# A change to a kernel

A Trainium2 kernel in raw Bass. Each change is traced through the code before it is run; then its result is given, and at the end why.

## The inputs

From the reference program:

~~~python
D_MODEL = 1024
BATCH = 1
SEQ = 256
DEPTH = 1
DEC_BATCH = 8
DEC_SEQ = 1
PAST_LEN = 1024
PAGE_SIZE = 128
H_A = 8
DH_A = 64
Q_BLOCK = 128
FORGET_BIAS = 7.0
H_B = 4
DK_B = 64
DV_B = 128
GLA_RANK = 16
GLA_TAU = 16.0
GLA_CHUNK = 64
N_EXPERTS = 32
TOP_K = 4
D_FF = 1024
SWIGLU_LIMIT = 7.0
SWIGLU_ALPHA = 1.702
MOE_BLOCK = 128
RMS_EPS = 1e-6
W_A = H_A * DH_A
WK_B = H_B * DK_B
WV_B = H_B * DV_B
IN_SIZES = (W_A, W_A, W_A, H_A, WK_B, WK_B, WV_B, WV_B, GLA_RANK, D_MODEL, D_MODEL)
D_IN = sum(IN_SIZES)
kernel_name = "fox_gla_parallel_moe_adaln_step"
_drawn_inputs = setup_inputs
def setup_inputs(seed: int = 0) -> dict:
    key = jax.random.key(seed)
    ks = jax.random.split(key, 40)
    n_pages = PAST_LEN // PAGE_SIZE
    n_phys = (DEC_BATCH * n_pages * 5) // 4
    f32 = jnp.float32
    def nrm(k, shape, scale):
        return jax.random.normal(k, shape, f32) * scale
    L = DEPTH
    d = D_MODEL
    inputs = {
        "x_prompt": nrm(ks[0], (BATCH, SEQ, d), 1.0),
        "x_sample": nrm(ks[1], (DEC_BATCH, DEC_SEQ, d), 1.0),
        "c_prompt": nrm(ks[2], (BATCH, d), 1.0),
        "c_sample": nrm(ks[3], (DEC_BATCH, d), 1.0),
        "cache_k": nrm(ks[4], (L, n_phys, PAGE_SIZE, H_A, DH_A), 1.0),
        "cache_v": nrm(ks[5], (L, n_phys, PAGE_SIZE, H_A, DH_A), 1.0),
        "cache_logf": jax.nn.log_sigmoid(FORGET_BIAS + nrm(ks[6], (L, n_phys, PAGE_SIZE, H_A), 1.0)),
        "state_gla": nrm(ks[7], (L, DEC_BATCH, H_B, DK_B, DV_B), 0.5),
        "page_table": jax.random.permutation(ks[8], n_phys)[:DEC_BATCH * n_pages]
                          .reshape(DEC_BATCH, n_pages).astype(jnp.int32),
        "g_mix": 1.0 + nrm(ks[9], (L, d), 0.01),
        "g_ffn": 1.0 + nrm(ks[10], (L, d), 0.01),
        "g_final": 1.0 + nrm(ks[11], (d,), 0.01),
        "w_ada": nrm(ks[12], (L, d, 6 * d), 0.5 * d ** -0.5),
        "b_ada": nrm(ks[13], (L, 6 * d), 0.01),
        "w_in": nrm(ks[14], (L, d, D_IN), d ** -0.5),
        "b_f": FORGET_BIAS + nrm(ks[15], (L, H_A), 0.5),
        "w_alpha": nrm(ks[16], (L, GLA_RANK, WK_B), GLA_RANK ** -0.5),
        "b_alpha": nrm(ks[17], (L, WK_B), 0.5),
        "g_gla": 1.0 + nrm(ks[18], (L, WV_B), 0.01),
        "w_branch": nrm(ks[19], (L, W_A + WV_B, d), W_A ** -0.5),
        "w_o": nrm(ks[20], (L, d, d), d ** -0.5),
        "w_router": nrm(ks[21], (L, d, N_EXPERTS), d ** -0.5),
        "b_router": nrm(ks[22], (L, N_EXPERTS), 0.01),
        "w_gu": nrm(ks[23], (L, N_EXPERTS, d, 2 * D_FF), d ** -0.5),
        "b_gu": nrm(ks[24], (L, N_EXPERTS, 2 * D_FF), 0.01),
        "w_d": nrm(ks[25], (L, N_EXPERTS, D_FF, d), D_FF ** -0.5),
        "b_d": nrm(ks[26], (L, N_EXPERTS, d), 0.01),
    }
    return inputs
def setup_inputs(seed=0):
    import zlib
    import numpy as np
    out = dict(_drawn_inputs(seed))
    spreads = {}
    factors = {'cache_k': 6.706,
     'cache_v': 5.467,
     'cache_logf': 200.0,
     'g_mix': 3.969,
     'g_ffn': 13.88,
     'g_final': 187.055,
     'g_gla': 30.05,
     'b_router': 24.821,
     'b_gu': 100.561,
     'b_d': 200.0}
    for name, (base, spread) in spreads.items():
        noise = np.random.default_rng([zlib.crc32(name.encode()), seed]).standard_normal(out[name].shape)
        drawn = base * np.exp(spread * noise) if base else spread * noise
        out[name] = __import__('jax').numpy.asarray(drawn.astype(out[name].dtype))
    for name, factor in factors.items():
        out[name] = (out[name] * factor).astype(out[name].dtype)
    return out
~~~

## The kernel

This version passes the check below. Parts that the changes do not touch are left out, as marked.

~~~python
from contextlib import ExitStack
import concourse.bass as bass
import numpy as np
from concourse import mybir
F32 = mybir.dt.float32
I32 = mybir.dt.int32
U32 = mybir.dt.uint32
ALU = mybir.AluOpType
ACT = mybir.ActivationFunctionType
AX_X = mybir.AxisListType.X
P = 128
D = 1024
# ... lines 13 to 23 left out
CAP = 64
PCAP = CAP - NS
# ... lines 26 to 29 left out
MAX_ROUNDS = -(-TP // PCAP)
# ... lines 31 to 35 left out
EXP_CLAMP = 80.0
QA, KA, VA, FA = 0, 512, 1024, 1536
QB, KB, VB = 1544, 1800, 2056
RB, ALR, GA, GB = 2568, 3080, 3096, 4120
TOK_TILES = [(0, 128), (128, 128), (256, 8)]
RING = ("ada0:0 ada1:1 qa:4 ada2:2 ada3:3 ka:5 K0:0 va:1 K1:2 fqk:3 K2:4 K3:0 vb:5 K4:2 rb:1 K5:4 K6:3 ga0:0 K7:5 "
        "ga1:2 ada4:4 ada5:1 ada6:3 V0:0 V1:5 V2:4 V3:1 state:3 gb0:0 V4:5 V5:4 V6:1 V7:2 ada7:5 gb1:4 ada8:1 ada9:2 "
        "ada10:3 ada11:5 wb0:0 wb1:1 wo0:2 wo1:3")
ITEMS = [pair.split(":")[0] for pair in RING.split()]
SLOT_OF = {pair.split(":")[0]: int(pair.split(":")[1]) for pair in RING.split()}
WIN = {"qa": (QA, 512), "ka": (KA, 512), "va": (VA, 512), "fqk": (QB, 512), "vb": (VB, 512),
       "rb": (RB, 512), "ga0": (GA, 512), "ga1": (GA + 512, 512), "gb0": (GB, 512), "gb1": (GB + 512, 512)}
SLOTS = 6
PLACES = 8
SLOT = 512 * KT
H2_BANKS = (0, 1, 7, 5)
LAST = ["gb1", "ada11", "wb0", "wb1", "wo0", "wo1"]
# ... lines 53 to 58 stand in the diff
            "b_alpha": (76, 2)}
N_VEC = 78
N_SMALL = 800
def decoder_step(nc, x_prompt, x_sample, c_prompt, c_sample, cache_k, cache_v, cache_logf, state_gla,
                 page_table, g_mix, g_ffn, g_final, w_ada, b_ada, w_in, b_f, w_alpha, b_alpha, g_gla,
                 w_branch, w_o, w_router, b_router, w_gu, b_gu, w_d, b_d,
                 y_prompt, y_sample, k_prompt, v_prompt, logf_prompt, gla_prompt,
                 k_sample, v_sample, logf_sample, gla_sample):
    with ExitStack() as ctx:
        def sb(name, shape, dt=F32):
            return ctx.enter_context(nc.sbuf_tensor(name, shape, dt))
        def sem(name):
            return ctx.enter_context(nc.semaphore(name))
        ps = ctx.enter_context(nc.psum_tensor("ps", [P, 8, 512], F32))
        ring = sb("ring", [P, SLOTS, SLOT])
        early = sb("early", [P, 2 * D + SLOT])
        zone = sb("zone", [P, 8656 + SLOT])
# ... lines 76 to 78 left out
        before = sb("before", [P, P])
        after = sb("after", [P, P])
        keep_s_le_t = sb("keep_s_le_t", [P, CH])
        slots_iota = sb("slots_iota", [P, PCAP])
# ... lines 83 to 87 left out
        modT = sb("modT", [P, 48, 9])
        gain1 = sb("gain1", [P, KT, 9])
        gain2 = sb("gain2", [P, KT, 9])
# ... lines 91 to 110 left out
        ALLP = slice(0, P)
        tok = part(early, ALLP, 0, 3, D)
# ... lines 113 to 130 left out
        past_lf = tok[:, 0, 0:512].rearrange("p (a j) -> p a j", j=PAGES)
        past_suffix = tok[:, 0, 512:1024].rearrange("p (a j) -> p a j", j=PAGES)
# ... lines 133 to 146 left out
        q_first = tok[:, :, :].rearrange("p a (b c) -> p (a b) c", c=WA)
# ... lines 148 to 152 left out
        kd_tok = tok[:, 0, 0:512].rearrange("p (i c k) -> p i c k", i=2, c=NCH)
        stack = tok[:, 1:3, :].rearrange("p a b -> p (a b)").rearrange("p (c h v) -> p c h v", c=NCH, h=HB)
# ... lines 155 to 164 left out
        xg = part(zone, ALLP, 2112, KT, 4, CAP)
# ... lines 166 to 170 left out
        b_gu_rows = part(zone, ALLP, 6208, 512)
        pick = part(zone, ALLP, 6720, 2, 4, PCAP)
        put = part(zone, ALLP, 7168, 3, 4, CAP)
        putT = part(zone, ALLP, 7936, 2, T)
        place = part(zone, ALLP, 8464, 3, NE)
        gates = part(zone, ALLP, 8560, 3, NE)
        w_r = part(attn_flat, ALLP, 0, KT, NE)
        b_d_sb = k_flat[0:NE, 0:D]
        gatesT = k_flat[0:NE, D:D + T]
        logitsT = gatesT
        sq_zone = part(zone, ALLP, 2112, 4, T)
        hidT = oT[:, :, :].rearrange("p a b -> p (a b)")[:, 0:KT * P].rearrange("p (k c) -> p k c", c=P)
        ye_tok = [v_tok[:, :, :].rearrange("p a b -> p (a b)"), gla_S[:, :, :, :].rearrange("p a b c -> p (a b c)")]
        oT_flat = oT[:, :, :].rearrange("p a b -> p (a b)")
        spare = {6: [[(gate_hid, 0, 2 * FF)], [(ye_tok[0], 0, FF), (ye_tok[1], FF, FF)]],
                 7: [[(zone, 0, 2 * FF)], [(oT_flat, 0, FF), (spare_1024, FF, FF)]]}
        def columns_in(homes, c):
# ... lines 188 to 193 stand in the diff
        def tiny(rows, *dims):
            off = at[0]
            at[0] += int(np.prod(dims))
            assert at[0] <= N_SMALL, at[0]
            return part(small, slice(0, rows), off, *dims)
        row_max = tiny(P, 16)
        row_sum = tiny(P, 16)
        ob_rms = row_sum[:, 0:12]
        row_inv = tiny(P, 16)
        b_last = tiny(P, 2 * NCH)
        la_new = tiny(P, 2, NS)
        qb_new = tiny(P, 2, NS, 2)
        s_new = tiny(P, HA, NS)
        f_diag = tiny(NS, HA, NS)
        f_new = tiny(P, HA, NS)
        dec_max = tiny(P, HA * NS)
# ... lines 210 to 254 left out
        vector_full, vector_free = sem("vector_full"), sem("vector_free")
# ... lines 256 to 262 left out
        def sig(name):
            if name not in named:
                named[name] = sem("s_" + name)
            return named[name]
        v_index, a_index, q_index = {}, {}, {}
# ... lines 268 to 310 left out
        def _(pe):
            def vector_bank(ahead=0):
                n = len(v_index) + ahead
                if n >= 3:
                    pe.wait_ge(vector_free, n - 2)
                return ps[:, 2 + n % 3, :]
            def vector_filled(ins, name):
                ins.then_inc(vector_full, 1)
                v_index[name] = len(v_index) + 1
# ... lines 320 to 327 left out
            def from_vector(name):
                pe.wait_ge(vector_free, v_index[name])
# ... lines 330 to 341 left out
            def turn_tokens(ks):
                for k in ks:
                    bank = vector_bank()
                    for t, (t0, tn) in enumerate(TOK_TILES):
                        ins = transpose(bank[:, t0:t0 + tn], tok[0:tn, t, feature_columns(k)])
# ... lines 347 to 391 left out
            def turn_modulation(n):
# ... lines 393 to 396 left out
                vector_filled(ins, f"modT{n}")
# ... lines 398 to 441 left out
            mod_flat = modT[:, :, :].rearrange("p a b -> p (a b)")
# ... lines 443 to 605 left out
            for s in range(11):
# ... lines 607 to 623 left out
                elif s in (1, 3, 4):
                    modulate(4, ps[:, 7, :], [{1: 0, 3: 1, 4: 2}[s]])
                elif s in (5, 7, 8):
# ... lines 627 to 737 left out
            def branch_tile(n, m):
# ... lines 739 to 743 left out
                if m == KT - 1:
                    freed[f"wb{n}"] = (vector_full, len(v_index))
            arrived(pe, "wb0")
            pe.wait_ge(sig("oT"), 1)
            for m in range(KT):
# ... lines 749 to 751 left out
                if m == 4:
# ... lines 753 to 755 left out
                    for k in range(KT):
                        rows = slice(NE * (k % 4), NE * (k % 4) + NE)
                        ins = pe.matmul(bank[rows, 0:9], w_r[:, k, :], modT[:, 24 + k, 0:9],
# ... lines 759 to 792 left out
            for m in range(KT):
# ... lines 794 to 799 left out
                    ins = pe.matmul(bank[:, 0:T], wo[m // 4][:, k, feature_columns(m % 4)], hT[:, k, :],
                                    start=(k == 0), stop=(k == KT - 1))
                vector_filled(ins, f"out{m}")
                if m % 4 == 3:
                    freed[f"wo{m // 4}"] = (vector_full, len(v_index))
                if m == 5:
                    raw_logits(range(4))
            raw_logits(range(4, KT - 1))
            pe.wait_ge(sig("sq_sum"), 1)
            token_squares(sq_sum, False)
            raw_logits(range(KT - 1, KT)).then_inc(routed("raw_full")[0], 1)
            pe.wait_ge(sig("x1_sq"), KT)
            token_squares(sq_zone[:, (KT - 1) % 4, :], True).then_inc(routed("x1_sums")[0], 1)
            pe.wait_ge(*routed("raw_taken"))
            for t, (t0, tn) in enumerate(TOK_TILES):
                ins = pe.matmul(ps[0:tn, 6, t * NE:(t + 1) * NE], raw_parts[:, t0:t0 + tn], row_in_32,
                                start=True, stop=True)
# ... lines 817 to 823 stand in the diff
                    ins = transpose(ps[:, H2_BANKS[n], k * P:(k + 1) * P], xT[:, 4 * g + k, t * P:(t + 1) * P])
                ins.then_inc(sig("h2_full"), 1)
            def gate_bias(par, banks):
                for c in banks:
                    for j in range(2):
                        rows = slice(NE * c, NE * c + NE)
# ... lines 830 to 850 stand in the diff
                pe.wait_ge(sig("read"), q * 10 + 3)
                for t, (t0, tn) in enumerate(TOK_TILES):
                    ins = transpose(ps[0:NE, 6, t0:t0 + tn], gates[0:tn, t, :])
                ins.then_inc(sig("bias_filled"), 1)
                pe.wait_ge(sig("bias_taken"), 1)
                for m in range(KT):
                    if m >= 2:
                        pe.wait_ge(sig("bias_taken"), m)
                    elif m == 1:
                        pe.wait_ge(sig("read"), q * 10 + 4)
                    pe.matmul(ps[:, 6 + m % 2, 0:T], b_d_sb[:, feature_columns(m)], gatesT,
                              start=True, stop=True).then_inc(sig("bias_filled"), 1)
                for g in range(2):
                    pe.wait_ge(sig("bias_taken"), KT + g)
                    for k in range(4):
                        n = VEC_ROWS["g_final"][0] + 4 * g + k
                        ins = pe.matmul(ps[:, 6 + g, feature_columns(k)], vecT[:, n:n + 1].to_broadcast([P, P]),
                                        ident[:, :], start=True, stop=True)
                    ins.then_inc(sig("bias_filled"), 1)
            def gather(q, cold):
                pe.wait_ge(sig("pick_ready"), q + 1)
                for i in range(KT // 2):
                    if i >= 2:
                        pe.wait_ge(sig("read"), q * 10 + (i - 1))
                    elif not cold:
                        pe.wait_ge(sig("read"), q * 10 + (i - 1))
                    bank = ps[:, 6 + i % 2, :]
                    for kk in range(2):
                        k = 2 * i + kk
                        for t in range(2):
                            ins = pe.matmul(bank[:, kk * 4 * PCAP:(kk + 1) * 4 * PCAP], tok[:, t, k * P:(k + 1) * P],
# ... lines 882 to 901 stand in the diff
                return places[slot]
            def gate_up(q, par, edge, cold, gone, half_by_half=False, between=None, by_tile=False, in_halves=False, units=False):
                n = q * 2 + par
                if not cold:
                    if par == 0:
                        pe.wait_ge(sig("rows_ready"), q + 1)
                    pe.wait_ge(sig("up_clipped" if half_by_half else "hid_ready"), n)
                    gate_bias(par, range(4))
                for k in range(KT):
                    order = (0, 2, 1, 3) if in_halves and k == KT - 1 else range(4)
                    in_spare = cold and edge and k >= KT - SPARES
                    if cold and edge and k == KT - SPARES:
                        pe.wait_ge(sig("spares_landed"), 16 * sum(len(h) for i in range(KT - SPARES, KT) for h in spare[i]))
                    if by_tile and not in_spare:
                        w = expert_slot("gu", k, q, par, edge, gone)[:, 0:2 * 2 * FF].rearrange("p (j c) -> p j c", j=2)
                    elif units and k == KT - 2:
                        pe.wait_ge(sig("units_landed"), 16 * sum(len(homes) for homes in unit.values()))
# ... lines 919 to 926 stand in the diff
                        for j in range(2):
                            cols = slice(c * 512, (c + 1) * 512)
                            if in_spare:
                                rows = columns_in(spare[k][j], c)
                            elif units and (j, k) in unit:
                                rows = columns_in(unit[j, k], c)
                            else:
                                rows = w[:, j, cols] if by_tile else w_two[j][:, k % 2, cols]
                            ins = pe.matmul(ps[64 * j:64 * j + CAP, c, :], xg[:, k, 2 * par + j, :], rows,
                                            start=False, stop=(k == KT - 1), skip_group_check=True)
                            if not by_tile and k % 2 == 1 and c == 3:
                                ins.then_inc(sig("spares_used" if units and (j, k) in unit else "slots_used"), 1)
                        if in_halves and k == KT - 1 and c == 2:
# ... lines 940 to 945 stand in the diff
                return slice((k // 4) * 4 * P + k % 4, (k // 4 + 1) * 4 * P, 4)
            def turn_last_hidden(rnd, q, n):
                if n < 3:
                    pe.wait_ge(sig("hid_half"), rnd * 3 + (n + 1))
                else:
                    pe.wait_ge(sig("hid_ready"), q * 2 + 2)
                if n < 2:
                    pe.wait_ge(sig("half_added"), rnd * 2 * KT + (KT + 7 + n))
                for k in range(2):
                    c0 = (n // 2) * 2 * P + k * P
                    ins = transpose(ps[:, 6 + n % 2, c0:c0 + P], hid[:, n * 2 * P + k:(n + 1) * 2 * P:2])
                ins.then_inc(sig("hid_turned" if n < 2 else "filled"), 1)
            def keep_busy(bank, n):
                for _ in range(n):
                    pe.matmul(ps[:, bank, 0:P], ones[:, :], ones[:, :], start=True, stop=True, skip_group_check=True)
            def turn_hidden(q, par, first, last_rnd=None, after_bias=False):
                pe.wait_ge(sig("hid_ready"), q * 2 + (par + 1))
                for g in range(2):
                    if last_rnd is not None:
                        pe.wait_ge(sig("half_added"), last_rnd * 2 * KT + (7 + g))
                    if par == 0 or first:
                        pe.wait_ge(sig("read"), q * 10 + (3 + 2 * par + g))
# ... lines 968 to 973 left out
                    ins.then_inc(sig("filled"), 1)
            def turn_put(q, last=False):
                pe.wait_ge(sig("put_ready"), q + 1)
                for par in range(2):
                    if last:
                        pe.wait_ge(sig("added"), q * KT + (par - 1 + KT))
                    else:
                        pe.wait_ge(sig("read"), q * 10 + (7 + par))
# ... lines 982 to 984 left out
                    ins.then_inc(sig("filled"), 1)
            def down(q, par, edge, cold, gone, rnd=0, in_rows=False):
                n = q * 2 + par
                if not cold:
                    pe.wait_ge(sig("ye_ready"), n)
                for k in range(KT):
# ... lines 991 to 993 left out
                    elif in_rows and kk % 2 == 0:
                        pe.wait_ge(sig("read"), q * 10 + (9 + kk // 2))
                    elif kk == 0:
                        pe.wait_ge(sig("read"), q * 10 + (5 + 2 * par + s))
# ... lines 998 to 1004 left out
                    elif in_rows or kk == 0:
# ... lines 1006 to 1016 left out
            def early_half(rnd, q):
                pe.wait_ge(sig("ye_ready"), (q - 1) * 2 + 1)
                for m in range(KT):
                    if m >= 2:
                        pe.wait_ge(sig("half_added"), rnd * 2 * KT + (m - 1))
                    else:
                        pe.wait_ge(sig("read"), q * 10 + (3 + m))
                    pe.matmul(ps[:, 6 + m % 2, 0:T], ye_tok[0][:, feature_columns(m)], putT[:, 0, :],
                              start=True, stop=True).then_inc(sig("half_summed"), 1)
            def half_products(rnd, q, blocks):
                for m in blocks:
                    if m >= 2:
                        pe.wait_ge(sig("half_added"), rnd * 2 * KT + (KT + m - 1))
                    else:
                        pe.wait_ge(sig("ye_ready"), q * 2 + 1)
                        pe.wait_ge(sig("read"), q * 10 + (7 + m))
                        if m == 0:
                            pe.wait_ge(sig("read"), q * 10 + 8)
# ... lines 1035 to 1055 left out
            def last_quad(rnd, q):
                def between(s):
                    if s == 0:
                        turn_put(q, True)
                    elif s == 1:
                        half_products(rnd, q, range(6))
                    elif s == 2:
# ... lines 1063 to 1079 left out
                for t in range(2):
                    final_turns(rnd, q, t)
                final_samples(rnd)
            def combine(q, pars=(0, 1)):
                pe.wait_ge(sig("ye_ready"), q * 2 + 2)
                pe.wait_ge(sig("read"), q * 10 + 10)
                for m in range(KT):
                    if m >= 2:
                        pe.wait_ge(sig("added"), q * KT + (KT + m - 1))
                    else:
                        pe.wait_ge(sig("read"), q * 10 + (15 + m))
                    for par in pars:
                        ins = pe.matmul(ps[:, 6 + m % 2, 0:T], ye_tok[par][:, feature_columns(m)], putT[:, par, :],
                                        start=(par == pars[0]), stop=(par == 1))
                    ins.then_inc(sig("summed"), 1)
            def quad(q, first, cold, gone, bias=False, units=False):
                if bias:
# ... lines 1097 to 1104 stand in the diff
                    down(q - 1, 1, False, False, gone)
                    turn_hidden(q, 0, first, after_bias=bias)
                    combine(q - 1)
                    gate_up(q, 1, False, False, gone)
                down(q, 0, False, cold, gone)
                turn_hidden(q, 1, first)
                turn_put(q)
                gather(q + 1, False)
            def one_round(rnd):
                q = rnd * QUADS
                cold = isinstance(rnd, int)
                if not cold:
                    pe.wait_ge(sig("added"), q * KT + KT)
# ... lines 1118 to 1124 stand in the diff
                quad(q, True, cold, gone)
                with pe.Fori(1, UNIT_QUAD) as i:
                    quad(q + i, False, False, gone)
                quad(q + UNIT_QUAD, False, False, GONE, units=cold)
                quad(q + BIAS_QUAD, False, False, GONE, bias=cold)
# ... lines 1130 to 1136 stand in the diff
            with pe.If(rounds > 1):
                with pe.Fori(1, rounds) as rnd:
                    one_round(rnd)
        @block.scalar
        def _(act):
            def dma(out, in_, name):
                act.dma_start(out, in_).then_inc(sig(name), 16)
            def row(vec, n, width=P):
                return vec[0].rearrange("(r p) -> r p", p=width)[0:n, :]
            dma(c_rows[0:1, :], c_prompt, "c_rows")
            dma(c_rows[1:9, :], c_sample, "c_rows")
            vectors = {"b_ada": b_ada, "g_mix": g_mix, "g_ffn": g_ffn, "g_gla": g_gla, "b_alpha": b_alpha}
            for name, (r0, n) in VEC_ROWS.items():
                if r0 >= 72:
                    dma(plain_rows[r0 - 72:r0 - 72 + n, :], row(vectors[name], n), "vec_rows")
                    continue
                src = row(vectors[name], n // 2, 2 * P) if name != "g_final" else g_final.rearrange("(r p) -> r p", p=2 * P)
# ... lines 1154 to 1161 left out
            def copy_out(dst, name, rows=P, cols=T, func=ACT.Copy, scale=1.0):
# ... lines 1163 to 1166 left out
                nc.scalar.activation(dst, src, func, scale=scale).then_inc(scalar_free, 1)
            def log1p_exp(x, ready, done):
# ... lines 1169 to 1171 left out
                nc.scalar.activation(x, x, ACT.Ln, bias=1.0).then_inc(sig(done), 1)
# ... lines 1173 to 1176 left out
            for t, (t0, tn) in enumerate(TOK_TILES):
                if t:
                    act.wait_ge(sig("ssq"), t)
                nc.scalar.activation(junk[0:tn, :], tok[0:tn, t, :], ACT.Square,
# ... lines 1181 to 1183 left out
            def take_rows(n, bank_no):
                act.wait_ge(sig(f"mod{n}_full"), 1)
                if n:
                    act.wait_ge(vector_full, v_index["o_past1" if n == 1 else "modT1"])
# ... lines 1188 to 1194 left out
            for k in range(1, KT, 2):
                nc.scalar.activation(hT[:, k, 0:TP], hT[:, k, 0:TP], ACT.Copy,
                                     scale=gain1[:, k, 0:1]).then_inc(sig("h_odd"), 1)
            for i in range(3):
                copy_out(qT[:, i, :], f"q{i}", scale=SCALE)
            take_half_rows(1)
            copy_out(qT[:, 3, :], "q3", scale=SCALE)
            act.wait_ge(vector_free, v_index["shift1"])
            for k in range(1, KT, 2):
                nc.scalar.activation(hT[:, k, 0:TP], hT[:, k, 0:TP], ACT.Identity, bias=modT[:, k, 0:1])\
                    .then_inc(sig("h_odd"), 1)
            copy_out(mod_rows, "q_shift_rows", cols=WA, scale=SCALE)
# ... lines 1207 to 1222 left out
            copy_out(qbT[:, 0, :], "qb0", scale=DK ** -0.5)
            token_rows("k", 0)
            copy_out(qbT[:, 1, :], "qb1", scale=DK ** -0.5)
# ... lines 1226 to 1237 left out
            nc.scalar.activation(e_k.rearrange("p a b -> p (a b)"), d, ACT.Exp, scale=-1.0)\
# ... lines 1239 to 1246 left out
            def head_exp(h):
                act.wait_ge(sig("neg_max"), h + 1)
                sc = attn[:, h % 2, :]
                nc.scalar.activation(sc[:, 0:P], sc[:, 0:P], ACT.Exp, bias=row_max[:, 2 * h:2 * h + 1],
                                     accum_out=row_sum[:, 2 * h:2 * h + 1])
                nc.scalar.activation(sc[:, P:3 * P], sc[:, P:3 * P], ACT.Exp,
                                     bias=row_max[:, 2 * h + 1:2 * h + 2],
                                     accum_out=row_sum[:, 2 * h + 1:2 * h + 2]).then_inc(sig("exps"), 1)
            def head_turned(h):
                if h >= 2 and h % 2 == 0:
                    act.wait_ge(sig("pv_even"), h // 2)
                if h >= 2 and h % 2 == 1:
                    act.wait_ge(vector_full, v_index[f"o{h // 2 - 1}"])
# ... lines 1260 to 1300 left out
            act.wait_ge(vector_free, v_index["ob1"])
            nc.scalar.activation(ob_sq[:, 0:8, :], ob_tok, ACT.Square).then_inc(sig("ob_squares_root"), 1)
            take_gates(1)
            act.wait_ge(sig("new_rows_taken"), 1)
            nc.scalar.activation(ob_sq[:, 8:12, :], new_rows, ACT.Square).then_inc(sig("ob_squares_root"), 1)
            act.wait_ge(sig("ob_var_scaled"), 1)
            nc.scalar.activation(ob_rms, ob_rms, ACT.Sqrt).then_inc(sig("ob_squares_root"), 1)
            take_gates(1)
            take_rows(1, 7)
            take_gates(4)
            take_rows(2, 7)
            def squares(x_ready, sq_ready):
                for k in range(KT):
                    act.wait_ge(sig(x_ready), k + 1)
                    nc.scalar.activation(sq_zone[:, k % 4, :], xT[:, k, :], ACT.Square).then_inc(sig(sq_ready), 1)
            squares("x1", "x1_sq")
            act.wait_ge(*routed("x1_var"))
# ... lines 1318 to 1324 stand in the diff
            act.wait_ge(*routed("top_shift"))
            nc.scalar.activation(logits, logits, ACT.Exp).then_inc(sig("top_exp"), 1)
            def take_gathered(q):
                for i in range(KT // 2):
                    act.wait_ge(sig("filled"), q * 10 + (i + 1))
                    for kk in range(2):
                        k = 2 * i + kk
                        ins = nc.scalar.activation(
                            xg[:, k, :, 0:PCAP],
# ... lines 1334 to 1349 stand in the diff
                nc.scalar.activation(out, gate, ACT.Sigmoid, scale=ALPHA).then_inc(sig("sig_ready"), 1)
            def take_last_hidden(rnd, q, n):
                if n < 2:
                    act.wait_ge(sig("hid_turned"), rnd * 2 + (n + 1))
                else:
                    act.wait_ge(sig("filled"), q * 10 + (7 + n))
                c0 = (n // 2) * 2 * P
                nc.scalar.activation(hidT[:, 2 * n:2 * n + 2, :].rearrange("p a b -> p (a b)"),
                                     ps[:, 6 + n % 2, c0:c0 + 2 * P], ACT.Copy).then_inc(sig("hid_taken" if n < 2 else "read"), 1)
            def last_sigmoid(rnd, q, n):
                cols = slice(n * 2 * P, (n + 1) * 2 * P)
                if n < 3:
                    act.wait_ge(sig("gate_half"), rnd * 3 + (n + 1))
                else:
                    act.wait_ge(sig("gate_ready"), q * 2 + 2)
                nc.scalar.activation(sig_ps[:, cols], hid[:, cols], ACT.Sigmoid, scale=ALPHA)\
                    .then_inc(sig("sig_half" if n < 3 else "sig_ready"), 1)
            def take_hidden(q, par):
                for g in range(2):
                    act.wait_ge(sig("filled"), q * 10 + (5 + 2 * par + g))
                    nc.scalar.activation(hidT[:, 4 * g:4 * g + 4, :].rearrange("p a b -> p (a b)"), ps[:, 6 + g, :],
                                         ACT.Copy).then_inc(sig("read"), 1)
            def take_put(q, last=False):
                for par in range(2):
                    act.wait_ge(sig("filled"), q * 10 + ((7 if last else 9) + par))
                    nc.scalar.activation(putT[:, par, :], ps[:, 6 + par, 0:T], ACT.Copy).then_inc(sig("read"), 1)
# ... lines 1376 to 1380 left out
            def finish(rnd, q):
# ... lines 1382 to 1386 left out
                for t in range(2):
# ... lines 1388 to 1391 left out
                    nc.scalar.activation(x2_inv[:, t:t + 1], x2_ss[:, t:t + 1], ACT.Sqrt,
                                         bias=eps_col[:, 0:1], scale=1.0 / D).then_inc(sig("x2_roots"), 1)
                act.wait_ge(sig("x2_turned"), rnd * 3 + 3)
                nc.scalar.activation(x2_inv[0:NS, 2:3], ps[0:NS, 6, 0:1], ACT.Sqrt,
                                     bias=eps_col[0:NS, 0:1], scale=1.0 / D).then_inc(sig("x2_roots"), 1)
                act.wait_ge(sig("x2_samples"), rnd * 3 + 3)
                nc.scalar.activation(tok[0:NS, 2, :], ps[0:NS, 4:6, :].rearrange("p a b -> p (a b)"), ACT.Copy,
                                     scale=x2_inv[0:NS, 2:3]).then_inc(sig("y_samples"), 1)
# ... lines 1400 to 1406 left out
                take_last_hidden(rnd, q, 0)
                last_sigmoid(rnd, q, 1)
                last_sigmoid(rnd, q, 2)
                take_last_hidden(rnd, q, 1)
                last_sigmoid(rnd, q, 3)
                take_last_hidden(rnd, q, 2)
                take_last_hidden(rnd, q, 3)
            def quad(q, first, gone, cold=False):
                sigmoid(q, 0, apart=cold)
                if not first:
                    take_output(q - 1, 1, gone)
                take_hidden(q, 0)
                sigmoid(q, 1)
                take_output(q, 0, gone)
                take_hidden(q, 1)
                take_put(q)
                take_gathered(q + 1)
# ... lines 1424 to 1431 stand in the diff
                quad(q, True, gone, cold=isinstance(rnd, int))
                with act.Fori(1, UNIT_QUAD) as i:
                    quad(q + i, False, gone)
                with act.Fori(UNIT_QUAD, QUADS - 1) as i:
                    quad(q + i, False, GONE)
                last_quad(rnd, q + (QUADS - 1))
                finish(rnd, q + (QUADS - 1))
            act.wait_ge(sig("gla_stored"), 32)
            act.wait_ge(sig("stored_early"), 16 * 6)
            one_round(0)
            act.wait_ge(sig("rounds"), 1)
            rounds = act.value_load(rounds_i[0:1, 0:1], min_val=1, max_val=MAX_ROUNDS)
            with act.If(rounds > 1):
                with act.Fori(1, rounds) as rnd:
                    one_round(rnd)
        @block.vector
        def _(dve):
# ... lines 1449 to 1453 left out
            def take(name):
                dve.wait_ge(vector_full, v_index[name])
                return ps[:, 2 + (v_index[name] - 1) % 3, :]
            def give(ins, name, then_read=False):
                ins.then_inc(vector_free, 1)
                if then_read:
                    dve.wait_ge(vector_free, v_index[name])
# ... lines 1461 to 1470 left out
            def take_tokens(ks):
                for k in ks:
# ... lines 1473 to 1489 left out
            def modulation_half(half, name):
                first = KT * (1 - half)
                b = vec["b_ada"][:, first:first + KT].rearrange("p (q j) -> p q j", j=2)
                give(V.tensor_tensor(modT[:, first:first + KT, :].rearrange("p (q j) c -> p q j c", j=2),
# ... lines 1494 to 1496 left out
            def modulation(n):
                bank = take(f"modT{n}")
                b = vec["b_ada"][:, 16 * n:16 * n + 16].rearrange("p (q j) -> p q j", j=4)
                give(V.tensor_tensor(modT[:, 16 * n:16 * n + 16, :].rearrange("p (q j) c -> p q j c", j=4),
                                     bank.rearrange("p (j q c) -> p q j c", j=4, q=4)[:, :, :, 0:9],
                                     b.unsqueeze(3).to_broadcast([P, 4, 4, 9]), ALU.add),
                     f"modT{n}", then_read=True)
# ... lines 1504 to 1507 left out
            V.scalar_tensor_tensor(out=gain1[:, :, :], in0=modT[:, KT:2 * KT, :], scalar=1.0,
# ... lines 1509 to 1516 left out
            chain(V.tensor_tensor(hT[:, :, TP:T], hT[:, :, TP:T], modT[:, 0:KT, 1:9], ALU.add))
            for k in range(0, KT, 2):
                V.tensor_scalar(hT[:, k, 0:TP], hT[:, k, 0:TP], modT[:, k, 0:1], None, ALU.add)\
# ... lines 1520 to 1764 left out
            dve.wait_ge(vector_free, v_index["kv11"])
# ... lines 1766 to 1814 left out
            for m in range(KT):
                give(V.tensor_tensor(hT[:, m, :], take(f"y0_{m}")[:, 0:T], gaT[m], ALU.mult), f"y0_{m}")
                if m == 0:
                    modulation(2)
                    chain(V.scalar_tensor_tensor(out=gain2[:, :, :], in0=modT[:, 32:32 + KT, :], scalar=1.0,
                                                 in1=across(vec["g_ffn"], 9), op0=ALU.add, op1=ALU.mult))
                    dve.wait_ge(sig("w_r"), 32)
                    V.tensor_tensor(wr_gain, w_r, gain2[:, :, 0:1].to_broadcast([P, KT, NE]), ALU.mult)\
# ... lines 1823 to 1841 left out
            def set_rows(q):
                V.tensor_copy(expert_row, row_in_32[:, bass.ds(q * 4, 4)].unsqueeze(2).to_broadcast([P, 4, CAP]))\
                    .then_inc(sig("rows_ready"), 1)
            set_rows(0)
            for m in range(KT):
# ... lines 1847 to 1855 left out
                V.tensor_tensor(tmp, branch[:, TP:T], modT[:, gate, 1:9], ALU.mult)
                give(V.scalar_tensor_tensor(out=xT[:, m, 0:TP], in0=branch[:, 0:TP], scalar=modT[:, gate, 0:1],
# ... lines 1858 to 1861 left out
                V.tensor_tensor(xs_gain[:, m, :], xT[:, m, TP:T], gain2[:, m, 1:9], ALU.mult)\
# ... lines 1863 to 1890 left out
            chain(V.tensor_tensor(xs_gain, xs_gain, modT[:, 24:24 + KT, 1:9], ALU.add))
            V.tensor_copy(xg[:, :, :, PCAP:CAP], xs_gain.unsqueeze(2).to_broadcast([P, KT, 4, NS]))
# ... lines 1893 to 1899 left out
            def set_pick(q):
                for t in range(2):
                    ins = V.tensor_tensor(pick[:, t, :, :], slots_iota[:, :].unsqueeze(1).to_broadcast([P, 4, PCAP]),
                                          place[:, t, bass.ds(q * 4, 4)].unsqueeze(2).to_broadcast([P, 4, PCAP]),
                                          ALU.is_equal)
                ins.then_inc(sig("pick_ready"), 1)
            def set_put(q, qq):
                dve.wait_ge(sig("filled"), q * 10 + 4)
                dve.wait_ge(sig("pick_ready"), q + 1)
                for t in range(2):
                    V.tensor_tensor(put[:, t, :, 0:PCAP], pick[:, t, :, :],
                                    gates[:, t, bass.ds(qq * 4, 4)].unsqueeze(2).to_broadcast([P, 4, PCAP]), ALU.mult)
                V.tensor_tensor(put[0:NS, 2, :, PCAP:CAP], ident[0:NS, 0:NS].unsqueeze(1).to_broadcast([NS, 4, NS]),
# ... lines 1913 to 1925 left out
            def swiglu(q, par, first, gone, after_turn=None, units=False):
# ... lines 1927 to 1930 left out
                if after_turn is not None:
                    dve.wait_ge(sig("filled"), after_turn)
# ... lines 1933 to 1940 left out
            def add_tile(m):
                bank = ps[:, 6 + m % 2, :]
                V.tensor_tensor(sample_acc[:, m, :], sample_acc[:, m, :], bank[:, TP:T], ALU.add)
                return V.scalar_tensor_tensor(out=xT[:, m, 0:TP], in0=bank[:, 0:TP], scalar=modT[:, 40 + m, 0:1],
# ... lines 1945 to 1949 left out
            def last_swiglu(rnd, q):
                n = q * 2 + 1
                for part_no in range(4):
# ... lines 1953 to 1957 left out
                    elif part_no == 2:
# ... lines 1959 to 1978 left out
            def last_quad(rnd, q, qq):
# ... lines 1980 to 1991 left out
                chain(V.tensor_tensor(sample_acc, sample_acc, modT[:, 40:40 + KT, 1:9], ALU.mult))
                chain(V.tensor_tensor(xT[:, :, TP:T], xT[:, :, TP:T], sample_acc, ALU.add))
                last_swiglu(rnd, q)
            def quad(q, qq, first, cold, gone, units=False):
                if cold:
# ... lines 1997 to 1999 left out
                if cold:
# ... lines 2001 to 2007 left out
                if cold:
# ... lines 2009 to 2012 left out
            def one_round(rnd):
                q = rnd * QUADS
                cold = isinstance(rnd, int)
                if not cold:
                    chain(V.memset(sample_acc, 0.0))
                    V.memset(gates[0:NS, 2, :], 0.0)
                    V.tensor_scalar(place[:, 0:2, :], place[:, 0:2, :], float(-PCAP), None, ALU.add)\
# ... lines 2020 to 2022 left out
                if cold:
# ... lines 2024 to 2026 left out
                gone = SPARES if cold else GONE
                quad(q, 0, True, cold, gone)
                with dve.Fori(1, UNIT_QUAD) as i:
                    quad(q + i, i, False, False, gone)
                quad(q + UNIT_QUAD, UNIT_QUAD, False, False, GONE, units=cold)
                if cold:
# ... lines 2033 to 2038 left out
            def finish(rnd, q):
                def samples(g):
                    ms = slice(4 * g, 4 * g + 4)
                    return V.tensor_tensor(qk_new[:, ms, :], ps[:, ms, TP:T], modT[:, 40 + 4 * g:44 + 4 * g, 1:9], ALU.mult)
                for m in range(KT):
                    dve.wait_ge(sig("summed"), q * KT + (m + 1))
                    V.scalar_tensor_tensor(out=xT[:, m, 0:TP], in0=ps[:, m, 0:TP], scalar=modT[:, 40 + m, 0:1],
# ... lines 2046 to 2064 left out
            def rounds_and_gates():
# ... lines 2066 to 2068 left out
                for r in range(1, MAX_ROUNDS):
                    ins = V.tensor_scalar(thresholds[:, r - 1:r], rounds_f[:, 0:1], float(PCAP * r), None, ALU.is_gt)
# ... lines 2071 to 2097 left out
        def _(sp):
# ... lines 2099 to 2104 left out
            def load(item):
# ... lines 2106 to 2125 left out
                elif item == "qa":
# ... lines 2127 to 2130 left out
                elif item in WIN:
# ... lines 2132 to 2135 left out
                elif item[0] in "KV":
# ... lines 2137 to 2141 left out
                elif item == "state":
# ... lines 2143 to 2145 left out
                elif item[1] == "b":
# ... lines 2147 to 2157 left out
            sp.dma_start(tok[:, 0:2, :], x_prompt[0].rearrange("(t p) d -> p t d", p=P)).then_inc(sig("x_tok"), 16)
            sp.dma_start(tok[0:NS, 2, :], x_sample.rearrange("b s d -> (b s) d")).then_inc(sig("x_tok"), 16)
            for item in ITEMS:
# ... lines 2161 to 2166 left out
                if item == "ga0":
                    sp.wait_ge(vector_free, v_index["f_tok"])
# ... lines 2169 to 2186 left out
            def load_expert(kind, q, qq, par, edge, gone, phase_one=False, by_tile=False, units=False):
                for i in range(8 if kind == "gu" else 4):
# ... lines 2189 to 2191 left out
                    if phase_one and edge:
                        if i == 2:
                            sp.wait_ge(vector_free, v_index["ob_new"])
# ... lines 2195 to 2219 left out
                    elif kind == "gu":
# ... lines 2221 to 2279 left out
            sp.dma_start(y_sample.rearrange("b s d -> (b s) d"), tok[0:NS, 2, :]).then_inc(sig("stored"), 16)
# ... lines 2281 to 2283 left out
        def _(pool):
# ... lines 2285 to 2301 left out
            nc.gpsimd.iota(slots_iota[:, :], pattern=[[1, PCAP]], base=1, channel_multiplier=0,
# ... lines 2303 to 2311 left out
            pool.wait_ge(vector_free, v_index["q_rows"])
# ... lines 2313 to 2319 left out
            pool.wait_ge(vector_free, v_index["vb_rows"])
# ... lines 2321 to 2337 left out
            pool.wait_ge(vector_free, v_index["kv11"])
# ... lines 2339 to 2341 left out
            pool.wait_ge(vector_free, v_index["ob1"])
# ... lines 2343 to 2346 left out
            for c in range(4):
                nc.gpsimd.dma_start(b_gu_rows[NE * c:NE * c + NE, :], b_gu[0, :, c * 512:(c + 1) * 512])\
                    .then_inc(sig("b_gu_rows"), 16)
# ... lines 2350 to 2372 left out
~~~

## The check

Each version is built for the chip and then run in the instruction-level simulator with its race detector on. The run must end, and the outputs must be finite and agree with the reference within bounds. A version can fail by a data race, a semaphore race, a deadlock, NaN or inf, wrong values, a read of memory that it has not written, or a refusal by the build. The simulator fills memory that was never written with NaN and refuses most reads of bytes that still belong to an earlier tile. The race detector takes semaphore waits and drains, with what follows from them, as order. Queue order serves between TensorE's matmuls and transposes, except in the row-tile case below; on another engine it does not order a compute instruction's write after an earlier compute instruction's read, whatever the distance. It also counts as data races, when nothing orders them, two engines on one PSUM bank and 32-partition quadrant, reads included; two matmuls from different row tiles of one tiling mode into one bank and quadrant; and two Pool instructions in which different Q7 cores both read or both write the same 16 partitions, the cores being counted from each operand's start partition. A wait on an engine's compute instruction covers its earlier compute instructions. Most reads of SBUF or PSUM bytes last written under another tensor's name are refused, padding included.

## Change 1, to the kernel above

~~~diff
--- before.py
+++ after.py
@@ -53,6 +53,7 @@
 EXPERT_SLOTS = [SLOT_OF[item] for item in LAST[0:4]] + [7] + [SLOT_OF[item] for item in LAST[4:6]] + [6]
 SPARES = 2
 GONE = SPARES + 2
+FIRST_PARTS = [(0, (0, 1)), (0, (2, 3)), (0, (4, 5, 6, 7)), (1, range(8))]
 ROUTE_PE = ("raw_full", "x1_sums", "raw_summed", "places", "counts")
 ROUTE_DVE = ("raw_taken", "x1_var", "x1_inv", "chosen", "top_shift")
 VEC_ROWS = {"b_ada": (0, 48), "g_mix": (48, 8), "g_ffn": (56, 8), "g_final": (64, 8), "g_gla": (72, 4),
@@ -188,6 +189,8 @@
             for home, c0, width in homes:
                 if c0 <= c * 512 < c0 + width:
                     return home[:, c * 512 - c0:(c + 1) * 512 - c0]
+        def first_columns(k):
+            return ps[:, 6 + k // 4, (k % 4) * 2 * PCAP:(k % 4 + 1) * 2 * PCAP]
         expert_row = dec_scores[:, :, :].rearrange("p a b -> p (a b)")[:, 0:4 * CAP].rearrange("p (e c) -> p e c", c=CAP)
         sample_acc = dec_scores[:, :, :].rearrange("p a b -> p (a b)")[:, 4 * CAP:4 * CAP + KT * NS].rearrange("p (k c) -> p k c", c=NS)
         at = [0]
@@ -817,7 +820,7 @@
             ins.then_inc(routed("raw_summed")[0], 1)
             pe.wait_ge(scalar_free, len(a_index))
             for n in range(4):
-                t, g = n // 2, n % 2
+                t, g = n % 2, n // 2
                 if n == 2:
                     pe.wait_ge(*routed("x1_var"))
                 for k in range(4):
@@ -830,21 +833,19 @@
                         pe.matmul(ps[64 * j:64 * j + CAP, c, :], expert_row[rows, 2 * par + j, :],
                                   b_gu_rows[rows, :], start=True, stop=False,
                                   skip_group_check=True)
-            pe.wait_ge(sig("rows_ready"), 1)
-            pe.wait_ge(sig("b_gu_rows"), 64)
-            pe.wait_ge(vector_free, len(v_index))
-            gate_bias(0, (2, 3))
             pe.wait_ge(*routed("chosen"))
             bank = ps[:, 6, 256:512]
             pe.matmul(bank[:, 0:NE], before[:, :], chosen[:, 0, :], start=True, stop=True)
             pe.matmul(bank[:, NE:2 * NE], ones[:, :], chosen[:, 0, :], start=True, stop=False)
             pe.matmul(bank[:, NE:2 * NE], before[:, :], chosen[:, 1, :], start=False, stop=True)\
                 .then_inc(routed("places")[0], 1)
+            pe.wait_ge(sig("rows_ready"), 1)
+            pe.wait_ge(sig("b_gu_rows"), 64)
+            pe.wait_ge(vector_free, len(v_index))
             pe.matmul(ps[:, 4, 0:NE], ones[:, :], chosen[:, 0, :], start=True, stop=False)
             pe.matmul(ps[:, 4, 0:NE], ones[:, :], chosen[:, 1, :], start=False, stop=True)\
                 .then_inc(routed("counts")[0], 1)
-            pe.wait_ge(sig("h2_tok"), 2)
-            gate_bias(0, (0, 1))
+            gate_bias(0, (2, 3))
             def output_bias(q):
                 pe.wait_ge(sig("b_d"), 16)
                 pe.wait_ge(sig("gates"), 1)
@@ -882,20 +883,21 @@
                                             pick[:, t, :, :].rearrange("p e s -> p (e s)"),
                                             start=(t == 0), stop=(t == 1))
                     ins.then_inc(sig("filled"), 1)
-            def gather_half(par):
-                if par == 0:
+            def gather_part(n):
+                par, ks = FIRST_PARTS[n]
+                if n == 0:
                     pe.wait_ge(sig("pick_ready"), 1)
-                for i in range(2):
-                    if par:
-                        pe.wait_ge(sig("read"), 1 + i)
-                    bank = ps[:, 6 + i, :]
-                    for kk in range(4):
-                        k = 4 * i + kk
-                        for t in range(2):
-                            ins = pe.matmul(bank[:, kk * 2 * PCAP:(kk + 1) * 2 * PCAP], tok[:, t, k * P:(k + 1) * P],
-                                            pick[:, t, 2 * par:2 * par + 2, :].rearrange("p e s -> p (e s)"),
-                                            start=(t == 0), stop=(t == 1))
-                    ins.then_inc(sig("filled"), 1)
+                    pe.wait_ge(sig("h2_tok"), 2)
+                elif n == 1:
+                    pe.wait_ge(sig("h2_tok"), 4)
+                elif n == 3:
+                    pe.wait_ge(sig("read"), 3)
+                for k in ks:
+                    for t in range(2):
+                        ins = pe.matmul(first_columns(k), tok[:, t, k * P:(k + 1) * P],
+                                        pick[:, t, 2 * par:2 * par + 2, :].rearrange("p e s -> p (e s)"),
+                                        start=(t == 0), stop=(t == 1))
+                ins.then_inc(sig("filled"), 1)
             def expert_slot(kind, i, q, par, edge, gone):
                 _, slot, value = expert_load(kind, i, q, par, edge, gone)
                 pe.wait_ge(landed[slot], value)
@@ -919,8 +921,10 @@
                     elif k % 2 == 0 and not in_spare:
                         w_two = [expert_slot("gu", k + j, q, par, edge, gone)[:, 0:2 * 2 * FF].rearrange("p (k c) -> p k c", k=2)
                                  for j in range(2)]
-                    if k % 2 == 0 and (cold or (par == 1 and half_by_half)):
-                        pe.wait_ge(sig("read"), 1 + k // 4 + 2 * par)
+                    if cold and k % 2 == 0:
+                        pe.wait_ge(sig("read"), min(1 + k // 2, 3))
+                    elif k == 0 and par == 1 and half_by_half:
+                        pe.wait_ge(sig("read"), 4)
                     elif k % 2 == 0 and par == 0:
                         pe.wait_ge(sig("read"), q * 10 + (k // 2 + 1))
                     for c in order:
@@ -940,6 +944,8 @@
                             ins.then_inc(sig("half_full"), 1)
                     if by_tile:
                         ins.then_inc(sig("spares_used" if in_spare else "slots_used"), 1)
+                    if cold and k in (0, 1, 6):
+                        gather_part({0: 1, 1: 2, 6: 3}[k])
                     if between is not None and k % 2 == 1:
                         between(k // 2)
             def hidden_columns(k):
@@ -1097,8 +1103,6 @@
                     output_bias(q)
                 gate_up(q, 0, first, cold, SPARES if units else gone, by_tile=first, units=units)
                 if first:
-                    if cold:
-                        gather_half(1)
                     gate_up(q, 1, False, False, gone, cold, by_tile=True)
                     turn_hidden(q, 0, first)
                 else:
@@ -1118,7 +1122,8 @@
                     pe.wait_ge(sig("y_ready"), rnd * 2)
                     pe.wait_ge(sig("y_samples"), rnd)
                 if cold:
-                    gather_half(0)
+                    gather_part(0)
+                    gate_bias(0, (0, 1))
                 else:
                     gather(q, True)
                 gone = SPARES if cold else GONE
@@ -1130,7 +1135,6 @@
                 with pe.Fori(BIAS_QUAD + 1, QUADS - 1) as i:
                     quad(q + i, False, False, GONE)
                 last_quad(rnd, q + (QUADS - 1))
-            pe.wait_ge(sig("h2_tok"), 4)
             one_round(0)
             pe.wait_ge(sig("rounds"), 1)
             rounds = pe.value_load(rounds_i[0:1, 0:1], min_val=1, max_val=MAX_ROUNDS)
@@ -1318,7 +1322,7 @@
             nc.scalar.activation(x1_inv, x1_inv, ACT.Sqrt).then_inc(sig("x1_rms"), 1)
             act.wait_ge(*routed("x1_inv"))
             for n in range(4):
-                t, g = n // 2, n % 2
+                t, g = n % 2, n // 2
                 act.wait_ge(sig("h2_full"), n + 1)
                 nc.scalar.activation(tok[:, t, g * 512:(g + 1) * 512], ps[:, H2_BANKS[n], :], ACT.Copy,
                                      scale=x1_inv[:, t:t + 1]).then_inc(sig("h2_tok"), 1)
@@ -1334,16 +1338,14 @@
                             ps[:, 6 + i % 2, kk * 4 * PCAP:(kk + 1) * 4 * PCAP].rearrange("p (e s) -> p e s", s=PCAP),
                             ACT.Identity, bias=modT[:, 24 + k, 0:1], scale=gain2[:, k, 0:1])
                     ins.then_inc(sig("read"), 1)
-            def take_half(par):
-                for i in range(2):
-                    act.wait_ge(sig("filled"), 2 * par + i + 1)
-                    for kk in range(4):
-                        k = 4 * i + kk
-                        ins = nc.scalar.activation(
-                            xg[:, k, 2 * par:2 * par + 2, 0:PCAP],
-                            ps[:, 6 + i, kk * 2 * PCAP:(kk + 1) * 2 * PCAP].rearrange("p (e s) -> p e s", s=PCAP),
-                            ACT.Identity, bias=modT[:, 24 + k, 0:1], scale=gain2[:, k, 0:1])
-                    ins.then_inc(sig("read"), 1)
+            def take_part(n):
+                par, ks = FIRST_PARTS[n]
+                act.wait_ge(sig("filled"), n + 1)
+                for k in ks:
+                    ins = nc.scalar.activation(xg[:, k, 2 * par:2 * par + 2, 0:PCAP],
+                                               first_columns(k).rearrange("p (e s) -> p e s", s=PCAP),
+                                               ACT.Identity, bias=modT[:, 24 + k, 0:1], scale=gain2[:, k, 0:1])
+                ins.then_inc(sig("read"), 1)
             def sigmoid(q, par, apart=False):
                 act.wait_ge(sig("gate_ready"), q * 2 + (par + 1))
                 out, gate = (first_sig[:, :], first_gate) if apart else (sig_ps, hid)
@@ -1424,8 +1426,8 @@
             def one_round(rnd):
                 q = rnd * QUADS
                 if isinstance(rnd, int):
-                    take_half(0)
-                    take_half(1)
+                    for n in range(4):
+                        take_part(n)
                 else:
                     take_gathered(q)
                 gone = SPARES if isinstance(rnd, int) else GONE
~~~

### Trace

1. Hunks in order.
 - `FIRST_PARTS`: four parts, (par 0, k 0-1), (par 0, k 2-3), (par 0, k 4-7), (par 1, k 0-7).
 - `first_columns(k)`: a view of bank 6 or 7, 112 columns per k.
 - PE h2 transposes: `t, g` swapped over banks 0, 1, 7, 5.
 - Routing: the waits on `rows_ready`, `b_gu_rows` and `vector_free` move behind the places matmuls; `gate_bias(0, (2, 3))` moves behind counts; `gate_bias(0, (0, 1))` and its `h2_tok` wait leave this spot.
 - `gather_half` becomes `gather_part`.
 - `gate_up`: new waits on `read`, and parts 1, 2, 3 issued after k = 0, 1, 6.
 - `quad` loses `gather_half(1)`.
 - `one_round` starts with part 0, then `gate_bias(0, (0, 1))`.
 - The `h2_tok` wait for 4 before `one_round(0)` is removed.
 - ACT: same `t, g` swap; `take_half` becomes `take_part`, called four times.

2. h2 order. PE now makes n=0: (t0,g0) in bank 0; n=1: (t1,g0) in bank 1; n=2: (t0,g1) in bank 7; n=3: (t1,g1) in bank 5. ACT uses the same formula and writes `tok[:, t, g * 512:(g + 1) * 512]`, scaled by `x1_inv[:, t:t + 1]`. Both sides agree, and each (t,g) occurs once. The wait on `x1_var` stays at n == 2, where bank 7 is still the target. The bank sequence is unchanged.

3. Places ahead of the moved waits. The places matmuls write bank 6 columns 256:320. Vector banks are `2 + n % 3`, that is 2, 3, 4, so `vector_free` did not guard bank 6. The bank's logits from `raw_summed` feed `chosen`, for which PE still waits. Does `before` lose an ordering with `b_gu_rows`? The lines that build it and announce it are left out; `b_gu_rows` names a DMA into another tensor, and nothing printed makes it the signal for `before`. The counts matmuls write bank 4, a vector bank, and the `vector_free` wait still stands in front of them. `gate_bias(0, (2, 3))` follows all three waits, so its operands and banks 2 and 3 are covered.

4. Part 0. It waits for `pick_ready` 1 and `h2_tok` 2. It reads `tok[:, t, 0:256]` for t = 0, 1, which is g=0, from n=0 and n=1: exactly the first two increments. It writes bank 6 columns 0:112 and 112:224. DVE needs the places of bank 6 for `place`, and `pick` is compared with `place`, so `pick_ready` follows that read. The part increments `filled` to 1.

5. `gate_bias(0, (0, 1))`. Banks 0 and 1 held h2 n=0 and n=1, read by ACT before `h2_tok` 2, for which part 0 has waited on the same PE queue. The operand waits were passed before counts. In each of banks 0 to 3 the bias comes from one row tile, partitions 32c. No clash of two small row tiles in a bank arises.

6. Accumulation flags. The bias matmuls use start=True in banks 0-3, and `gate_up` continues with start=False. Are parts issued in the middle of that group harmful? Parts 1, 2, 3 write only banks 6 and 7. The Trainium skill's PSUM page says `first_mm` clears bits only in its own 2 KiB bank and written quadrants, so the open groups in banks 0-3 keep their bits. Within a part each column range runs t=0 then t=1 to completion before the next start, so no group is open when the bank's bits are cleared again; data stays.

7. Cold `gate_up`, par 0, by hand.
 - k=0: waits `read` 1. ACT's `take_part(0)` (after `filled` 1) has written `xg[:, 0:2, 0:2, 0:PCAP]`. Then part 1 waits `h2_tok` 4 and writes bank 6 columns 224:448.
 - Could ACT still be reading bank 6 then? `read` 1 is on the last activation of `take_part(0)`, and PE passed that wait before k=0. Ordered.
 - k=1: uses xg k=1 from part 0. Then part 2 writes bank 7 columns 0:448; ACT may meanwhile read bank 6 for `take_part(1)`, a different bank. Bank 7's h2 read was n=2, covered by `h2_tok` 4.
 - k=2: waits `read` min(2,3)=2, so k=2,3 are present. k=4: `read` 3, so k=4..7 are present. k=6: min(4,3)=3.
 - After k=6: part 3 waits `read` 3, so both banks are drained; it rewrites columns 0:448 in each and brings `filled` to 4.
 - k=7 needs nothing more.
 448 columns fit in 512.

8. SBUF overlap. `take_part(3)` writes `xg[:, k, 2:4, 0:PCAP]` while PE reads `xg[:, 7, 0:2, :]`: disjoint elements. `take_part(2)` writes k 4-7 while PE reads k 0-3. The sample columns `PCAP:CAP` are filled by DVE; part 0's `pick_ready` wait still stands before the first read, as it did at the head of the old first gather. `sq_zone` shares bytes with xg, but PE's last read of it precedes `filled` 1 on the same queue, and ACT waits for that.

9. par 1. The call passes `half_by_half=cold`, cold False. At k=0 the second branch waits `read` 4, which is `take_part(3)` for all eight k. At k=2, 4, 6 neither remaining branch applies; all of xg's par 1 is already there. `turn_hidden(q, 0, first)` waits `read` 3 for bank 6; value 3 now means bank 7 has been read, which alone would leave part 3's read of bank 6 open. PE has already passed `read` 4 in par 1's `gate_up`, so this closes by queue position.

10. Counts seen elsewhere. Totals are still `filled` 4 and `read` 4 for the first gather, so the later `q * 10 + n` values hold. `set_put` waits `filled` q*10+4, now met after k=6 instead of after par 0; all reads of `pick` are done by then. Some users on DVE stand in left-out lines, but the printed thresholds remain met.

11. Deadlock. ACT does four h2 copies, then waits `top_shift`, then `take_part(0)`. PE supplies places and counts before part 0's waits. Part 1's wait for `h2_tok` 4 is on ACT work that precedes `take_part(0)`, already finished when `read` 1 was seen. Part 3 needs `read` 3, hence `filled` 3, hence part 2, issued after k=1. ACT's `take_part(3)` needs `filled` 4 before its first `sigmoid`, and PE reaches that without the sigmoid. No cycle. The local `ins` of `gate_up` is not touched by the helper, and later calls in loops have cold False, so the parts are issued once.

12. Forecast. Riskiest is part 1's write to bank 6 just after ACT reads another part of that bank; the `read` 1 wait at k=0 closes it. The similar danger at `turn_hidden` closes through `read` 4. Remaining doubt lies in left-out lines, namely the readiness of `before` and unseen waits on `filled` or `read`. A pass is expected.

Verdict before the run: it passes the check (chance of passing: 88 in 100).

### Result

The version passed the check. It also gave the right result on a Trainium2 chip.

## Why change 1 passed

A near version deadlocked:

~~~text
DeadlockException: Deadlock detected!
simulate(): machine quiescent with 52 timeline(s) still parked — deadlock:
  core 0 I-10496: parked on SemWait { wait: SyncWait { sync_type: semaphore, id: 179, ant_name: Some("s_spares_used"), wait_mode: sem_ge_imm, wait_value: Some(2), wait_reg: None }, receive_overhead_ns: 0 }
  core 0 I-12798: parked on SemWait { wait: SyncWait { sync_type: semaphore, id: 179, ant_name: Some("s_spares_used"), wait_mode: sem_ge_imm, wait_value: Some(4), wait_reg: None }, receive_overhead_ns: 8 }
[cut]
~~~

From that version to this one:

~~~diff
--- before.py
+++ after.py
@@ -922,6 +922,6 @@
                         w_two = [expert_slot("gu", k + j, q, par, edge, gone)[:, 0:2 * 2 * FF].rearrange("p (k c) -> p k c", k=2)
                                  for j in range(2)]
-                    if cold and k in (0, 2, 4):
-                        pe.wait_ge(sig("read"), 1 + k // 2)
+                    if cold and k % 2 == 0:
+                        pe.wait_ge(sig("read"), min(1 + k // 2, 3))
                     elif k == 0 and par == 1 and half_by_half:
                         pe.wait_ge(sig("read"), 4)
~~~

The easiest place to break is k = 6 of the cold `gate_up`. By then `read` can reach only 3, because `gather_part(3)` is issued by `if cold and k in (0, 1, 6)` at the end of that same trip, and ACT's `take_part(3)` raises `read` to 4 only after `filled` 4. The line `if cold and k % 2 == 0` with `min(1 + k // 2, 3)` takes k = 6 itself and asks for 3.

In the near version, `k in (0, 2, 4)` lets k = 6 fall to `elif k % 2 == 0 and par == 0`, which asks for `q * 10 + (k // 2 + 1)`. With q = 0 that is 4, so PE waits for a copy of a part that it has yet to gather.

The printed part of the message fits but does not name that wait. With SPARES = 2, the cold edge tiles k = 6 and k = 7 are the first to increment `spares_used`, after their matmuls; the `units` quad adds to it later. PE stops before k = 6's, so the count stays at 0 and the waits for 2 and 4 are parked: likely followers, not the cause. The deciding rule comes from the code: a wait must not need work queued behind it on the same engine.

The trace in hindsight. The forecast was right. Step 7 decided it: "k=6: min(4,3)=3", with part 3 only "After k=6". Step 11 completes the circle by showing that `filled` 4 needs no sigmoid.

Step 7 did not ask what the following `elif` would demand at k = 6, namely `read` 4, and step 12 ranked the bank 6 write as riskiest instead.

Step 3's doubt over `before`, step 8's order of the sample columns before `pick_ready`, and step 10's other users rested on left-out lines. The pass shows no fault there in the simulator, and the chip run gave the right result.

To carry over. When gather work is interleaved into a loop that also waits for its copies, check at each trip, including the fall-through branches, that the awaited count needs no instruction issued later on the same engine.
